# A change to a kernel

A Trainium2 kernel in raw Bass for eight cores. Each change is traced through the code before it is run; then its result is given, and at the end why.

## The inputs

From the reference program:

~~~python
D_MODEL = 1024
BATCH = 8
SEQ = 4096
DEPTH = 1
D_MIX = 2 * D_MODEL
GMLP_WIDTH = D_MIX // 2
GMLP_HEAD_DIM = 128
GMLP_HEADS = GMLP_WIDTH // GMLP_HEAD_DIM
GMLP_CHUNK = 128
SSD_WIDTH = D_MIX - GMLP_WIDTH
SSD_HEAD_DIM = 64
SSD_HEADS = SSD_WIDTH // SSD_HEAD_DIM
SSD_GROUPS = 2
SSD_STATE = 128
SSD_CHUNK = 128
CONV_WIDTH = 5
CONV_CH = SSD_WIDTH + 2 * SSD_GROUPS * SSD_STATE
DT_MIN = 1e-3
DT_MAX = 1e-1
IN_COLS = 2 * GMLP_WIDTH + SSD_WIDTH + CONV_CH + 2 * SSD_HEADS
IN_SPLITS = [2 * GMLP_WIDTH, 2 * GMLP_WIDTH + SSD_WIDTH, 2 * GMLP_WIDTH + SSD_WIDTH + CONV_CH]
N_EGROUPS = 4
EXPERTS_PER_GROUP = 8
N_EXPERTS = N_EGROUPS * EXPERTS_PER_GROUP
TOP_K_IN_GROUP = 2
D_EXPERT = D_MODEL // 4
N_MOD = 6
EPS = 1e-6
kernel_name = 'hymba_gmlp_ssd_hiermoe_adaln_encoder'
def setup_inputs(seed: int = 0) -> dict:
    key = jax.random.key(seed)
    ks = jax.random.split(key, 32)
    nrm = jax.random.normal
    L = DEPTH
    def gain(k, shape):
        return 1.0 + 0.01 * nrm(k, shape, jnp.float32)
    def small(k, shape):
        return 0.01 * nrm(k, shape, jnp.float32)
    dt = jnp.exp(jax.random.uniform(ks[14], (L, SSD_HEADS)) * (math.log(DT_MAX) - math.log(DT_MIN)) + math.log(DT_MIN))
    dt_bias_f = dt + jnp.log(-jnp.expm1(-dt))
    dt2 = jnp.exp(jax.random.uniform(ks[15], (L, SSD_HEADS)) * (math.log(DT_MAX) - math.log(DT_MIN)) + math.log(DT_MIN))
    dt_bias_b = dt2 + jnp.log(-jnp.expm1(-dt2))
    return {
        'x': nrm(ks[0], (BATCH, SEQ, D_MODEL), jnp.float32),
        'c': nrm(ks[1], (BATCH, D_MODEL), jnp.float32),
        'w_ada': nrm(ks[2], (L, D_MODEL, N_MOD * D_MODEL), jnp.float32) * D_MODEL ** -0.5,
        'b_ada': small(ks[3], (L, N_MOD * D_MODEL)),
        'norm1_g': gain(ks[4], (L, D_MODEL)),
        'w_in': nrm(ks[5], (L, D_MODEL, IN_COLS), jnp.float32) * D_MODEL ** -0.5,
        'b_in': small(ks[6], (L, IN_COLS)),
        'gmlp_ln_g': gain(ks[7], (L, GMLP_WIDTH)),
        'gmlp_ln_b': small(ks[8], (L, GMLP_WIDTH)),
        'gmlp_w_s': nrm(ks[9], (L, GMLP_HEADS, GMLP_CHUNK, GMLP_CHUNK), jnp.float32) * GMLP_CHUNK ** -0.5,
        'gmlp_b_s': gain(ks[10], (L, GMLP_HEADS, GMLP_CHUNK)),
        'gmlp_out_g': gain(ks[11], (L, GMLP_WIDTH)),
        'conv_w': nrm(ks[12], (L, CONV_WIDTH, CONV_CH), jnp.float32) * CONV_WIDTH ** -0.5,
        'conv_b': small(ks[13], (L, CONV_CH)),
        'a_log_f': jnp.log(jax.random.uniform(ks[16], (L, SSD_HEADS), jnp.float32, 1.0, 16.0)),
        'a_log_b': jnp.log(jax.random.uniform(ks[17], (L, SSD_HEADS), jnp.float32, 1.0, 16.0)),
        'dt_bias_f': dt_bias_f,
        'dt_bias_b': dt_bias_b,
        'd_skip': gain(ks[18], (L, SSD_HEADS)),
        'ssd_norm_g': gain(ks[19], (L, SSD_WIDTH)),
        'w_out': nrm(ks[20], (L, D_MIX, D_MODEL), jnp.float32) * D_MIX ** -0.5,
        'norm2_g': gain(ks[21], (L, D_MODEL)),
        'w_router_g': nrm(ks[22], (L, D_MODEL, N_EGROUPS), jnp.float32) * D_MODEL ** -0.5,
        'b_router_g': small(ks[23], (L, N_EGROUPS)),
        'w_router_e': nrm(ks[24], (L, N_EGROUPS, D_MODEL, EXPERTS_PER_GROUP), jnp.float32) * D_MODEL ** -0.5,
        'b_router_e': small(ks[25], (L, N_EGROUPS, EXPERTS_PER_GROUP)),
        'w1': nrm(ks[26], (L, N_EXPERTS, D_MODEL, D_EXPERT), jnp.float32) * D_MODEL ** -0.5,
        'w3': nrm(ks[27], (L, N_EXPERTS, D_MODEL, D_EXPERT), jnp.float32) * D_MODEL ** -0.5,
        'w2': nrm(ks[28], (L, N_EXPERTS, D_EXPERT, D_MODEL), jnp.float32) * D_EXPERT ** -0.5,
        'final_g': gain(ks[29], (D_MODEL,)),
    }
~~~

## The kernel

This version passes the check below. Parts that the changes do not touch are left out, as marked.

~~~python
import contextlib
import numpy as np
import ml_dtypes
import concourse.bass as bass
import concourse.mybir as mybir
from concourse.bass_utils import run_bass_kernel_spmd
F32 = mybir.dt.float32
BF16 = mybir.dt.bfloat16
I32 = mybir.dt.int32
ALU = mybir.AluOpType
AF = mybir.ActivationFunctionType
AX = mybir.AxisListType
# ... lines 13 to 22 left out
        self.sem, self.n = sem, 0
    def up(self):
        self.n += 1
        return self.sem, 1
class Again:
    def __init__(self, sem, base, step):
        self.sem, self.base, self.step = sem, base, step
# ... lines 30 to 43 left out
def bcl(ap, shape):
    return ap.unsqueeze(2).to_broadcast(list(shape))
def bcm(ap, shape):
    return ap.unsqueeze(1).to_broadcast(list(shape))
def flat(t):
    return t[:].rearrange("p a b -> p (a b)")
def build_nc(S):
    TL, CPT = 512, 4
    NT, NCH = S // TL, S // 128
    NTL = (2 * S - 32) // 128 + 32
    LB = NCH - 1
# ... lines 55 to 66 left out
    w_in = din("w_in", [D, 4640])
# ... lines 68 to 103 left out
    P = Area(nc, lo, nc.sbuf_top)
    cbf = P.take("cbf_t", [128, 3 * 128 + 2 * 512], BF16)
    ident_bf, ones_bf, SL_bf = [cbf[:, i * 128:(i + 1) * 128] for i in range(3)]
    mk = [cbf[:, 384:896], cbf[:, 896:1408]]
    cf = P.take("cf_t", [128, 4, 128], F32)
    ident_f, ones_f, U_f, L_f = [cf[:, i, :] for i in range(4)]
# ... lines 110 to 120 left out
    E_F = P.take("E_F", [128, NCH, 16], F32)
    dec_F = P.take("dec_F", [128, NCH, 16], F32)
# ... lines 123 to 130 left out
    A = Area(nc, a0, a0 + 49664)
# ... lines 132 to 135 left out
    K = Area(nc, D0.hi, nc.sbuf_top)
    winx = A.take("winx", [128, 8, 1568], BF16)
    hT = [A.take("hT%d" % i, [128, 8, TL], BF16) for i in range(2)]
    xnb = [A.take("xnb%d" % i, [128, D], BF16) for i in range(4)]
# ... lines 140 to 144 left out
    pre = [D0.take("pre0", [128, 12, TL + 4], BF16), K.take("pre1", [128, 12, TL + 4], BF16), D2.take("pre2", [128, 12, TL + 4], BF16)]
    xs = [K.take("xs%d" % i, [128, 16, 64], BF16) for i in range(2)]
    Bt = [K.take("Bt%d" % i, [128, 256], BF16) for i in range(2)]
# ... lines 148 to 150 left out
    xw = K.take("xw", [128, 16, 64], BF16)
    cbk = [K.take("cbk%d" % i, [128, D], BF16) for i in range(2)]
    scT = [K.take("scT%d" % i, [128, 2, 128], BF16) for i in range(2)]
    dw = K.take("dw", [128, 9, CPT * 32], F32)
    E_B = K.take("E_B", [128, 3, CPT, 16], F32)
    W_B = K.take("W_B", [128, 3, CPT, 16], F32)
    dec_B = K.take("dec_B", [128, 3, CPT, 16], F32)
    sp = K.take("sp", [128, CPT, 2, 3, 16], BF16)
# ... lines 159 to 165 left out
    carry = K.take("carry", [128, 16, 64], F32)
# ... lines 167 to 209 left out
    ytm = K.take("ytm", [128, 16, 64], F32)
    xw2 = K.take("xw2", [128, 16, 64], BF16)
    cyf = K.take("cyf", [128, 16, 64], F32)
    cyb = [K.take("cyb%d" % i, [128, D], BF16) for i in range(2)]
    yTa = K.take("yTa", [128, 8, 128], BF16)
    yTb = [K.take("yTb%d" % i, [128, 8, 128], BF16) for i in range(2)]
# ... lines 216 to 244 left out
    PS = es.enter_context(nc.psum_tensor("PS", [128, 8 * 512], F32))
    def bk(b, n=1):
        return PS[:, b * 512:(b + n) * 512]
# ... lines 248 to 251 left out
    p_xT, p_md, p_pj, p_cv, p_raw, p_cs, p_ct, p_gt = [sem("p_" + i) for i in "xT md pj cv raw cs ct gt".split()]
    p_bs, p_xs, p_E, p_y, p_yo, p_S, p_fin = [sem("p_" + i) for i in "bs xs E y yo S fin".split()]
    a_c, a_sq, a_ev, a_cv, a_sc, a_E, a_cb, a_sp, a_dx, a_dg = [sem("a_" + i) for i in "c sq ev cv sc E cb sp dx dg".split()]
    v_q, v_ab, v_md, v_xn, v_hT, v_ed, v_raw, v_na, v_da, v_w, v_sp, v_ct, v_gt = \
        [sem("v_" + i) for i in "q ab md xn hT ed raw na da w sp ct gt".split()]
    v_xs, v_xw, v_y, v_yo, v_ca, v_g, v_jb = [sem("v_" + i) for i in "xs xw y yo ca g jb".split()]
    g_ms = sem("g_ms")
    d_c, d_c2, d_sel, d_tok, d_modr, d_cs, d_z, d_wc = [sem("d_" + i) for i in "c c2 sel tok modr cs z wc".split()]
    d_x, d_ada, d_wx, d_jb, d_wo = sems("d_x", 4), sems("d_ada", 6), sems("d_wx", 3), sems("d_jb", 2), sems("d_wo", 2)
# ... lines 261 to 268 left out
    JL = [STEPS[k] for k in sorted(STEPS)]
    JN = {j: i for i, j in enumerate(JL)}
    FIN = {1: 0, 4: 1, 5: 2, 6: 3}
    def sl_of(s):
        return slice(2 + (3 - s) * 128, 2 + (4 - s) * 128)
    def pe_backward(e):
        e.wait_ge(d_c, 96)
        e.wait_ge(v_xn, 4)
        for kp in range(4):
            pb = bk(kp).bitcast(BF16)
            for k2 in range(2):
                for c4 in range(4):
                    k = kp * 2 + k2
                    ins = e.transpose(out=pb[:, k2 * 512 + c4 * 128:k2 * 512 + (c4 + 1) * 128], in_=xnb[c4][:, k * 128:(k + 1) * 128],
                                      identity=ident_bf)
# ... lines 284 to 317 left out
        def emat(i, q):
            n, s = i // 4, i % 4
            if q == 0:
                e.wait_ge(v_gt, n + 1)
            e.wait_ge(d_RR[q], 16 * (i + 1))
            for d in range(2):
                if q > 0:
                    e.wait_ge(a_E, 8 * i + 2 * (q - 1) + d + 1)
                elif s > 0:
                    e.wait_ge(a_E, 8 * (i - 1) + 6 + d + 1)
                e.matmul(bk(2 + d), lhsT=gT[n % 2][:, (3 - s) * 2 + d, :], rhs=RR[:, d, q * 512:(q + 1) * 512], start=True, stop=False)
                e.matmul(bk(2 + d), lhsT=ident_bf, rhs=mk[d], start=False, stop=True).then_inc(p_E, 1)
        def ymat(i):
            n, s = i // 4, i % 4
            pr, sl = pre[n % 3], sl_of(s)
            e.wait_ge(v_g, 2 * i + 2)
            if i < LB:
                e.wait_ge(v_ca, i + 1)
            for j in range(8):
                e.matmul(bk(6, 2)[:, j * 128:(j + 1) * 128], lhsT=pr[:, j, sl], rhs=Ddiag[:, j, :], start=True, stop=False)
                for h in (2 * j, 2 * j + 1):
# ... lines 339 to 451 stand in the diff
                    if p + 1 < NT:
                        e.wait_ge(v_hT, 8 * (p + 1) + 8)
                    elif n >= 0:
                        e.wait_ge(a_sc, i + 1)
                    pb = bk(5).bitcast(BF16)
                    for c4 in range(4):
                        for d in range(2):
                            ins = e.transpose(out=pb[0:48, (c4 * 2 + d) * 128:(c4 * 2 + d + 1) * 128], in_=gp[:, c4, d].rearrange("p a h -> p (a h)"),
                                              identity=ident_bf)
                    ins.then_inc(p_gt, 1)
                if g == 8 and p in FIN:
                    e.wait_ge(v_jb, JN["row", FIN[p], 7] + 1)
                    if n >= 0:
                        e.wait_ge(v_ca, i + 1)
# ... lines 466 to 473 left out
    def act_backward(e):
# ... lines 475 to 478 left out
        def square(n, s):
            e.wait_ge(d_x[s], 16 * (n + 1))
            if 4 * n + s > 0:
                e.wait_ge(a_sq, 4 * n + s)
            e.activation(out=junk[:], in_=xin[s][:], func=AF.Square, accum_out=st[n % 2][:, s:s + 1]).then_inc(a_sq, 1)
# ... lines 484 to 501 left out
        def expo(i, q):
            for d in range(2):
                e.wait_ge(p_E, 8 * i + 2 * q + d + 1)
                if d == 0 and q == 0 and i >= 2:
                    e.wait_ge(p_y, i - 1)
                if d == 1 and i >= 1 and q % 2 == 0:
                    e.wait_ge(v_g, 2 * (i - 1) + q // 2 + 1)
                o = Ef[i % 2] if d == 0 else Eb
                e.activation(out=o[:, q * 4:(q + 1) * 4, :].rearrange("p h l -> p (h l)"), in_=bk(2 + d), func=AF.Exp).then_inc(a_E, 1)
        for p in range(NT + 2):
            n = p - 2
            for s in range(4):
                i = 4 * n + s
                if n >= 0:
                    e.wait_ge(p_bs, i + 1)
                    if i >= 2:
                        e.wait_ge(v_g, 2 * i - 2)
                    e.activation(out=flat(scT[i % 2]), in_=bk(5)[:, 256:512], func=AF.Copy)
                    if i >= 2:
                        e.wait_ge(p_S, i - 1)
                        e.wait_ge(d_B[i % 2], 16 * (i // 2))
                    e.activation(out=Bt[i % 2][:], in_=bk(5).bitcast(BF16)[:, 0:256], func=AF.Copy).then_inc(a_sc, 1)
                    expo(i, 0)
# ... lines 525 to 545 stand in the diff
                    e.activation(out=dw[:, 2, :], in_=dw[:, 2, :], func=AF.Exp).then_inc(a_sp, 1)
                    e.wait_ge(a_sp, 2 * p + 1)
                    e.activation(out=dw[:, 2, :], in_=dw[:, 2, :], func=AF.Ln, bias=1.0, scale=1.0).then_inc(a_sp, 1)
                if p < NT and s == 1:
                    t0 = 4 * (NT - 1 - p)
                    cs4, tot4 = [dw[:, k, :].rearrange("p (c h) -> p c h", h=32) for k in (4, 5)]
                    e.wait_ge(v_w, p + 1)
                    e.activation(out=dw[:, 7, :], in_=dw[:, 1, :], func=AF.Ln)
                    e.activation(out=dw[:, 6, :], in_=dw[:, 6, :], func=AF.Exp)
                    e.activation(out=dec_F[:, t0:t0 + 4, :], in_=tot4[:, :, 0:16], func=AF.Exp)
# ... lines 556 to 561 stand in the diff
                    e.wait_ge(p_cv, 12 * (p - 1) + g + 1)
                    e.activation(out=pre[(p - 1) % 3][:, j, 2:2 + TL], in_=bk(g % 4), func=AF.Silu, bias=convb_t[:, j:j + 1],
                                 scale=1.0).then_inc(a_cv, 1)
# ... lines 565 to 582 left out
    def dve_backward(v, Q):
# ... lines 584 to 597 left out
        def hTev(n, kp, bank):
            v.wait_ge(p_xT, 4 * n + kp + 1)
            if n >= 2 and kp == 0:
                v.wait_ge(d_hT[n % 2], 64 * (n // 2))
            for k2 in range(2):
                k = 2 * kp + k2
                v.tensor_scalar(out=hT[n % 2][:, k, :], in0=bk(bank).bitcast(BF16)[:, k2 * 512:(k2 + 1) * 512], scalar1=G1[:, k:k + 1],
                                scalar2=modc[:, k:k + 1], op0=ALU.mult, op1=ALU.add).then_inc(v_hT, 1)
# ... lines 606 to 629 left out
        for kp in range(4):
# ... lines 631 to 656 left out
        def dt_tail(p, s):
            t0 = 4 * (NT - 1 - p)
            if s == 0:
                v.wait_ge(v_raw, p + 1)
                if p > 0:
                    v.wait_ge(a_dx, p)
                v.tensor_scalar(out=m_, in0=dt_, scalar1=0.0, scalar2=None, op0=ALU.max).then_inc(*Q.up())
                v.wait_ge(Q.sem, Q.n)
                v.scalar_tensor_tensor(out=na, in0=m_, scalar=-2.0, in1=dt_, op0=ALU.mult, op1=ALU.add).then_inc(v_na, 1)
            if s == 2:
                v.wait_ge(a_dx, p + 1)
                v.tensor_tensor(out=W_F[:, t0:t0 + 4, :], in0=v3(w_)[:, :, 0:16], in1=v3(dt_)[:, :, 0:16], op=ALU.mult).then_inc(*Q.up())
                v.tensor_tensor(out=W_B[:, p % 3], in0=v3(w_)[:, :, 16:32], in1=v3(dt_)[:, :, 16:32], op=ALU.mult).then_inc(*Q.up())
                v.tensor_tensor(out=g_, in0=g_, in1=cs, op=ALU.subtract).then_inc(*Q.up())
                r4 = r_.rearrange("p (c d h) -> p c d h", d=2, h=16)
                for src, tile in ((cs, sp), (g_, gp)):
                    s4 = src.rearrange("p (c d h) -> p c d h", d=2, h=16)
                    v.wait_ge(Q.sem, Q.n)
                    v.tensor_copy(out=tile[:, :, :, 0, :], in_=s4).then_inc(*Q.up())
                    v.wait_ge(Q.sem, Q.n)
                    v.tensor_tensor(out=r4, in0=s4, in1=tile[:, :, :, 0, :], op=ALU.subtract).then_inc(*Q.up())
                    v.wait_ge(Q.sem, Q.n)
                    v.tensor_copy(out=tile[:, :, :, 1, :], in_=r4).then_inc(*Q.up())
                    v.wait_ge(Q.sem, Q.n)
                    v.tensor_tensor(out=tile[:, :, :, 2, :], in0=r4, in1=tile[:, :, :, 1, :], op=ALU.subtract).then_inc(
                        *(Q.up() if tile is sp else (v_sp, 1)))
        def job(key):
# ... lines 684 to 700 left out
            if j[0] == "wo":
# ... lines 702 to 704 left out
                v.scalar_tensor_tensor(out=wob[kc % 2][:], in0=b[:], scalar=ngc[:, kc:kc + 1], in1=acc[:], op0=ALU.mult, op1=ALU.mult).then_inc(v_jb, 1)
        def gated(i, g):
            hs = slice(g * 8, g * 8 + 8)
            v.wait_ge(a_E, 8 * i + 4 * g + 4)
            v.wait_ge(a_sc, i + 1)
            v.tensor_tensor(out=Ef[i % 2][:, hs, :], in0=Ef[i % 2][:, hs, :], in1=Eb[:, hs, :], op=ALU.add).then_inc(*Q.up())
            v.wait_ge(Q.sem, Q.n)
            v.tensor_tensor(out=Ef[i % 2][:, hs, :], in0=Ef[i % 2][:, hs, :], in1=bcm(scT[i % 2][:, g, :], [128, 8, 128]), op=ALU.mult).then_inc(v_g, 1)
        def y_add(i):
            v.wait_ge(p_y, i + 1)
            if i == 0:
                v.tensor_copy(out=yt[0][:], in_=bk(6, 2)).then_inc(v_y, 1)
# ... lines 717 to 782 stand in the diff
                v.wait_ge(p_gt, p + 1)
                if p == 0:
                    v.wait_ge(g_ms, 1)
                v.tensor_copy(out=gT[p % 2][0:48].rearrange("p c l -> p (c l)"), in_=bk(5).bitcast(BF16)[0:48, 0:1024]).then_inc(v_gt, 1)
            if (p, 4, 0) in STEPS:
                job(STEPS[p, 4, 0])
        gated(LB, 1)
        y_add(LB)
    pieces = []
    for n in range(32):
        for h in range(2):
            pieces.append((wc_d[n * 128:(n + 1) * 128, h * 2048:(h + 1) * 2048], w13p[n * 128:(n + 1) * 128, h * 2048:(h + 1) * 2048]))
# ... lines 795 to 807 stand in the diff
        for k in range(NPB):
            g.wait_ge(v_xs, k + 3)
            g.dma_start(out=pieces[k][0], in_=pieces[k][1]).then_inc(d_wc, 16)
    def sp_backward(q):
# ... lines 812 to 820 left out
        for k in range(8):
            if k >= 6:
                q.wait_ge(v_ab, k - 5)
            q.dma_start(out=adab[k % 6][:], in_=w_ada[k * 128:(k + 1) * 128, 0:2048]).then_inc(d_ada[k % 6], 16)
# ... lines 825 to 830 stand in the diff
            q.dma_start(out=gT[d][48:51].rearrange("p c l -> p (c l)"), in_=sel_d[48:51, 0:1024]).then_inc(d_sel, 16)
        q.dma_start(out=tok_d.rearrange("(p n) o -> p (n o)", p=128), in_=flat(carry)[:, 0:32 * S // 128]).then_inc(d_tok, 16)
        for s in range(4):
            q.wait_ge(v_xn, s + 1)
            xload(1, s)
        def jload(L):
            if L >= len(JL):
                return
            if L >= 2:
                q.wait_ge(v_jb, L - 1)
# ... lines 841 to 924 left out
    p_z, p_u, p_v, p_Tb, p_Ta, p_mx, p_op, p_Th, p_lg, p_rt = [sem("p_" + i) for i in "z u v Tb Ta mx op Th lg rt".split()]
    a_z, a_gu, a_gv, a_sv, a_sb, a_sg, a_s1, a_cy, a_ya, a_h2 = [sem("a_" + i) for i in "z gu gv sv sb sg s1 cy ya h2".split()]
    v_yt, v_cf, v_x2, v_R, v_yb, v_vn, v_Tb, v_Ta, v_yz, v_mx, v_g2, v_x1, v_h2, v_lg, v_sl, v_rp, v_ix = \
        [sem("v_" + i) for i in "yt cf x2 R yb vn Tb Ta yz mx g2 x1 h2 lg sl rp ix".split()]
    g_f = sem("g_f")
    d_wz, d_wl, d_f, d_f2, d_f3, d_tk = [sem("d_" + i) for i in "wz wl f f2 f3 tk".split()]
    d_h, d_xr, d_x1 = sems("d_h", 3), sems("d_xr", 3), sems("d_x1", 3)
# ... lines 932 to 934 left out
    NO = NCH - 1
    def upto(c):
        return max(0, min(c, NCH))
    def pe_forward(e):
        e.wait_ge(d_f, 6 * 16)
        e.wait_ge(v_ct, NT)
        for h in range(8):
            ins = e.matmul(bk(4)[:, h:h + 1], lhsT=gt[:, h * 128:(h + 1) * 128], rhs=ones_f[:, 0:1], start=True, stop=True)
        ins.then_inc(p_md, 1)
        def gproj(c, seg, b, done):
            for n in range(2):
                c0 = seg * 1024 + n * 512
                for k in range(8):
                    e.matmul(bk(b + n), lhsT=hTc[c % 3][:, k, :], rhs=wz[:, k, c0:c0 + 512], start=(k == 0), stop=False)
                ins = e.matmul(bk(b + n), lhsT=e0[:], rhs=bias3[:, seg, n * 512:(n + 1) * 512], start=False, stop=True)
# ... lines 950 to 955 stand in the diff
                ins = e.matmul(bk(6 + g), lhsT=BCc[c % 2][:, 0, g * 128:(g + 1) * 128],
                               rhs=xw2[:, g * 8:(g + 1) * 8, :].rearrange("p h d -> p (h d)"), start=True, stop=True)
            ins.then_inc(p_S, 1)
        def transp8(src, b, done):
            pb = bk(b).bitcast(BF16)
            for k in range(8):
                ins = e.transpose(out=pb[:, k * 128:(k + 1) * 128], in_=src[:, k * 128:(k + 1) * 128], identity=ident_bf)
            ins.then_inc(done, 1)
        for f in range(NCH + 4):
            a1, a2, a3 = 0 <= f - 1 < NCH, 0 <= f - 2 < NCH, 0 <= f - 3 < NCH
# ... lines 966 to 971 stand in the diff
                    e.wait_ge(a_h2, upto(f - 3))
                    e.wait_ge(v_lg, upto(f - 3))
                    if f < 4:
                        e.wait_ge(v_Tb, f - 1)
                        e.wait_ge(v_Ta, upto(f - 2))
                    for g in range(2):
# ... lines 978 to 991 stand in the diff
                if f == 0:
                    smat(0)
            if a1:
                if f < NCH:
                    e.wait_ge(v_yt, f)
                else:
                    e.wait_ge(a_h2, upto(f - 3))
                e.wait_ge(v_yb, f)
                transp8(yb, 4, p_Tb)
            if a2:
                e.wait_ge(a_ya, f - 1)
                e.wait_ge(v_lg, upto(f - 3))
                transp8(ya, 5, p_Ta)
# ... lines 1005 to 1014 left out
            if f >= 7 and f % 4 == 3:
                r = (f - 7) // 4
                e.wait_ge(v_sl, r + 1)
                e.wait_ge(v_Tb, upto(f))
                e.wait_ge(a_h2, upto(f - 3))
# ... lines 1020 to 1026 left out
                ins.then_inc(p_rt, 1)
            if a2:
# ... lines 1029 to 1040 stand in the diff
            if a3:
                e.wait_ge(v_h2, f - 2)
                e.wait_ge(v_Tb, upto(f))
# ... lines 1044 to 1046 left out
            if f < NCH:
                e.wait_ge(a_gu, f + 1)
                gproj(f, 1, 2, p_v)
            if a3:
                e.wait_ge(a_h2, f - 2)
                e.wait_ge(v_Ta, upto(f - 1))
# ... lines 1053 to 1055 left out
    def act_forward(e):
# ... lines 1057 to 1059 left out
        for f in range(NCH + 4):
            a1, a2, a3 = 0 <= f - 1 < NCH, 0 <= f - 2 < NCH, 0 <= f - 3 < NCH
# ... lines 1062 to 1108 left out
    def dve_forward(v, Q):
        v3 = lambda t: t[:].rearrange("p (h d) -> p h d", d=128)
        h3 = lambda ap: ap.rearrange("p (h d) -> p h d", d=64)
        def xw2op(c):
            v.wait_ge(d_xl[c % 2], 16 * (c // 2 + 1))
            if c > 0:
                v.wait_ge(p_S, NO + c)
            v.tensor_tensor(out=xw2[:], in0=xsc[c % 2][:], in1=bcl(W_F[:, c, :], [128, 16, 64]), op=ALU.mult).then_inc(v_x2, 1)
# ... lines 1117 to 1137 left out
        def own():
            v.wait_ge(Q.sem, Q.n)
# ... lines 1140 to 1150 left out
        def router_a(r):
            c0 = 4 * r
# ... lines 1153 to 1178 left out
        def router_b(r):
            c0 = 4 * r
# ... lines 1181 to 1191 left out
            for k, oh in ((0, 7), (1, 9)):
# ... lines 1193 to 1195 left out
                v.tensor_reduce(out=t1(k), in_=T(oh), axis=AX.X, op=ALU.add).then_inc(*Q.up())
                own()
# ... lines 1198 to 1211 stand in the diff
                v.wait_ge(a_sg, upto(f - 1))
                v.wait_ge(a_s1, upto(f - 2))
                if a1:
# ... lines 1215 to 1219 left out
                    own()
                    v.tensor_scalar(out=S_[:, 0:1], in0=S_[:, 6:7], scalar1=R_[:, 6:7], scalar2=1.0 / D, op0=ALU.add,
# ... lines 1222 to 1227 stand in the diff
                v.tensor_tensor(out=R_[:, 7:8], in0=R_[:, 5:6], in1=R_[:, 0:1], op=ALU.mult).then_inc(*Q.up())
                v.wait_ge(p_Tb, f - 1)
# ... lines 1230 to 1238 left out
            if f < NCH - 1:
                v.wait_ge(p_S, NO + f + 1)
                if f == 0:
                    v.tensor_copy(out=flat(cyf), in_=bk(6, 2)).then_inc(v_cf, 1)
# ... lines 1243 to 1248 stand in the diff
                if c >= 2:
                    v.wait_ge(d_h2[c % 2], 16 * (c // 2))
# ... lines 1251 to 1262 stand in the diff
                if f > 0:
                    v.wait_ge(v_yt, f)
                    v.tensor_tensor(out=y_[:], in0=y_[:], in1=ytm[:], op=ALU.add).then_inc(*Q.up())
                    own()
                v.wait_ge(a_z, f + 1)
                v.tensor_tensor(out=flat(y_), in0=flat(y_), in1=zs[:], op=ALU.mult).then_inc(v_yz, 1)
            if a1:
                v.wait_ge(p_mx, f)
                v.wait_ge(a_ya, f - 1)
                v.tensor_tensor(out=gt[:], in0=bk(6, 2), in1=flat(CB), op=ALU.add).then_inc(v_mx, 1)
                v.wait_ge(v_mx, f)
                v.wait_ge(a_gu, f)
                v.tensor_tensor(out=gt[:], in0=gt[:], in1=gu[(f - 1) % 2][:], op=ALU.mult).then_inc(v_g2, 1)
            if f >= 7 and f % 4 == 3:
# ... lines 1277 to 1284 stand in the diff
                v.wait_ge(d_xr[c % 3], 16 * (c // 3 + 1))
                v.tensor_tensor(out=xr[c % 3][:], in0=bk(0, 2), in1=xr[c % 3][:], op=ALU.add).then_inc(v_x1, 1)
# ... lines 1287 to 1448 left out
        def own():
            v.wait_ge(Q.sem, Q.n)
# ... lines 1451 to 1748 left out
def prep_inputs(inp, b):
# ... lines 1750 to 1753 left out
    S = m["x"].shape[0]
# ... lines 1755 to 1801 left out
def kernel(**inputs):
    x = np.asarray(inputs["x"])
    B, S, _ = x.shape
    if S not in _NC_CACHE:
# ... lines 1806 to 1820 left out
~~~

## The check

Each version is built for the chip and then run in the instruction-level simulator with its race detector on. The run must end, and the outputs must be finite and agree with the reference within bounds. A version can fail by a data race, a semaphore race, a deadlock, NaN or inf, wrong values, a read of memory that it has not written, or a refusal by the build. The simulator fills memory that was never written with NaN and refuses most reads of bytes that still belong to an earlier tile.

## Change 1, to the kernel above

~~~diff
--- before.py
+++ after.py
@@ -339,113 +339,147 @@
                     ins = e.matmul(bk(6, 2)[:, h * 64:(h + 1) * 64], lhsT=Ef[i % 2][:, h, :], rhs=xs[i % 2][:, h, :], start=False,
                                    stop=(h == 2 * j + 1))
             ins.then_inc(p_y, 1)
+        def bsmat(p, s):
+            n = p - 2
+            i, sl, pr = 4 * n + s, sl_of(s), pre[n % 3]
+            if s == 0:
+                e.wait_ge(a_cv, 12 * n + 4)
+                if p - 1 < NT:
+                    e.wait_ge(v_gt, p)
+            elif p + 1 < NT:
+                e.wait_ge(v_hT, 8 * (p + 1) + 2 * s)
+            if i > 0:
+                e.wait_ge(a_sc, i)
+            pb = bk(5).bitcast(BF16)
+            for g in range(2):
+                e.transpose(out=pb[:, g * 128:(g + 1) * 128], in_=pr[:, 8 + g, sl], identity=ident_bf)
+            for g in range(2):
+                ins = e.matmul(bk(5)[:, 256 + g * 128:256 + (g + 1) * 128], lhsT=pr[:, 8 + g, sl], rhs=pr[:, 10 + g, sl], start=True, stop=True)
+            ins.then_inc(p_bs, 1)
+        def xsmat(p, s):
+            n = p - 2
+            i, sl, pr = 4 * n + s, sl_of(s), pre[n % 3]
+            if s == 0:
+                e.wait_ge(a_cv, 12 * n + 12)
+                if p - 1 < NT:
+                    e.wait_ge(v_ct, p)
+            if i > 0:
+                e.wait_ge(v_xs, i)
+            if s == 1 and p < NT:
+                e.wait_ge(v_raw, p + 1)
+            if s == 2 and p < NT:
+                e.wait_ge(v_w, p + 1)
+            pb = bk(4).bitcast(BF16)
+            for j in range(8):
+                ins = e.transpose(out=pb[:, j * 128:(j + 1) * 128], in_=pr[:, j, sl], identity=ident_bf)
+            ins.then_inc(p_xs, 1)
+        def yofmat(i):
+            n, s = i // 4, i % 4
+            e.wait_ge(a_cb, i)
+            e.wait_ge(v_y, i)
+            for g in range(2):
+                ins = e.matmul(bk(6 + g), lhsT=pre[n % 3][:, 10 + g, sl_of(s)], rhs=cbk[i % 2][:, g * 512:(g + 1) * 512], start=True, stop=True)
+            ins.then_inc(p_yo, 1)
+        def smat_b(p, i):
+            e.wait_ge(a_sc, i + 1)
+            e.wait_ge(v_xw, i + 1)
+            if i > 0:
+                e.wait_ge(v_yo, i)
+            else:
+                e.wait_ge(v_jb, JN["bias", 0] + 1)
+            for g in range(2):
+                ins = e.matmul(bk(6 + g), lhsT=Bt[i % 2][:, g * 128:(g + 1) * 128],
+                               rhs=xw[:, g * 8:(g + 1) * 8, :].rearrange("p h d -> p (h d)"), start=True, stop=True)
+            ins.then_inc(p_S, 1)
+        def xnmat(p, kp, i):
+            if kp == 0:
+                e.wait_ge(v_xn, 4 * (p + 1) + 4)
+            if i >= 0:
+                e.wait_ge(a_sc, i + 1)
+            elif kp > 0:
+                e.wait_ge(v_hT, 8 * (p + 1) + 2 * kp)
+            elif p == 1:
+                e.wait_ge(v_gt, 1)
+            pb = bk(5).bitcast(BF16)
+            for k2 in range(2):
+                for c4 in range(4):
+                    k = kp * 2 + k2
+                    ins = e.transpose(out=pb[:, k2 * 512 + c4 * 128:k2 * 512 + (c4 + 1) * 128], in_=xnb[c4][:, k * 128:(k + 1) * 128],
+                                      identity=ident_bf)
+            ins.then_inc(p_xT, 1)
+        def dtmat(p, s, i):
+            if i >= 0:
+                e.wait_ge(v_xs, i + 1)
+            if s == 0:
+                if p == 0:
+                    e.wait_ge(v_md, 1)
+                    e.wait_ge(d_wx[2], 16)
+                elif p == 1:
+                    e.wait_ge(v_ct, 1)
+                for c4 in range(4):
+                    for k in range(8):
+                        ins = e.matmul(bk(4)[:, c4 * 32:(c4 + 1) * 32], lhsT=hT[p % 2][:, k, c4 * 128:(c4 + 1) * 128], rhs=winx[:, k, 1536:1568],
+                                       start=(k == 0), stop=(k == 7))
+                ins.then_inc(p_raw, 1)
+            if s == 1:
+                e.wait_ge(v_da, p + 1)
+                d3 = dw[:, 3, :].rearrange("p (c h) -> p c h", h=32)
+                o3 = bk(4)[:, 0:128].rearrange("p (c h) -> p c h", h=32)
+                e.matmul(o3[:, :, 0:16], lhsT=U_f, rhs=d3[:, :, 0:16], start=True, stop=True)
+                e.matmul(o3[:, :, 16:32], lhsT=L_f, rhs=d3[:, :, 16:32], start=True, stop=True)
+                e.matmul(bk(4)[:, 128:256], lhsT=ones_f, rhs=dw[:, 3, :], start=True, stop=True).then_inc(p_cs, 1)
+            if s == 3:
+                e.wait_ge(v_sp, p + 1)
+                pb = bk(4).bitcast(BF16)
+                for c4 in range(4):
+                    ins = e.transpose(out=pb[0:96, c4 * 128:(c4 + 1) * 128], in_=sp[:, c4].rearrange("p d a h -> p (d a h)"), identity=ident_bf)
+                ins.then_inc(p_ct, 1)
         for p in range(NT + 2):
             n = p - 2
-            pr = pre[n % 3]
             for s in range(4):
-                i, sl = 4 * n + s, sl_of(s)
+                i = 4 * n + s
                 if n >= 0:
-                    if s == 0:
-                        e.wait_ge(a_cv, 12 * n + 12)
-                        if p - 1 < NT:
-                            e.wait_ge(v_gt, p)
-                    elif p + 1 < NT:
-                        e.wait_ge(v_hT, 8 * (p + 1) + 2 * s)
-                    if i > 0:
-                        e.wait_ge(a_sc, i)
-                    pb = bk(5).bitcast(BF16)
-                    for g in range(2):
-                        e.transpose(out=pb[:, g * 128:(g + 1) * 128], in_=pr[:, 8 + g, sl], identity=ident_bf)
-                    for g in range(2):
-                        ins = e.matmul(bk(5)[:, 256 + g * 128:256 + (g + 1) * 128], lhsT=pr[:, 8 + g, sl], rhs=pr[:, 10 + g, sl], start=True, stop=True)
-                    ins.then_inc(p_bs, 1)
-                    if i > 0:
-                        e.wait_ge(v_xs, i)
-                    if s == 0 and p - 1 < NT:
-                        e.wait_ge(v_ct, p)
-                    if s == 1 and p < NT:
-                        e.wait_ge(v_raw, p + 1)
-                    if s == 2 and p < NT:
-                        e.wait_ge(v_w, p + 1)
-                    pb = bk(4).bitcast(BF16)
-                    for j in range(8):
-                        ins = e.transpose(out=pb[:, j * 128:(j + 1) * 128], in_=pr[:, j, sl], identity=ident_bf)
-                    ins.then_inc(p_xs, 1)
-                    emat(i, 0)
+                    bsmat(p, s)
+                    if s > 0:
+                        xsmat(p, s)
+                        emat(i, 0)
                 if p < NT:
                     proj(p, 3 * s)
                 if n >= 0:
-                    if i > 0:
-                        if s == 0 and p - 1 in FIN:
-                            e.wait_ge(v_jb, JN["bias", FIN[p - 1]] + 1)
+                    if s == 0:
+                        xsmat(p, s)
+                        emat(i, 0)
+                        if i > 0:
+                            if p - 1 in FIN:
+                                e.wait_ge(v_jb, JN["bias", FIN[p - 1]] + 1)
+                            ymat(i - 1)
+                        emat(i, 1)
+                    else:
+                        emat(i, 1)
                         ymat(i - 1)
-                    emat(i, 1)
-                    if i > 0:
-                        e.wait_ge(a_cb, i)
-                        e.wait_ge(v_y, i)
-                        for g in range(2):
-                            ins = e.matmul(bk(6 + g), lhsT=pr[:, 10 + g, sl], rhs=cbk[i % 2][:, g * 512:(g + 1) * 512], start=True, stop=True)
-                        ins.then_inc(p_yo, 1)
                 if p < NT:
                     proj(p, 3 * s + 1)
-                if p + 1 < NT:
-                    e.wait_ge(v_xn, 4 * (p + 1) + 4)
-                    if n >= 0:
-                        e.wait_ge(a_sc, i + 1)
-                    elif s > 0:
-                        e.wait_ge(v_hT, 8 * (p + 1) + 2 * s)
-                    elif p == 1:
-                        e.wait_ge(v_gt, 1)
-                    pb = bk(5).bitcast(BF16)
-                    for k2 in range(2):
-                        for c4 in range(4):
-                            k = s * 2 + k2
-                            ins = e.transpose(out=pb[:, k2 * 512 + c4 * 128:k2 * 512 + (c4 + 1) * 128], in_=xnb[c4][:, k * 128:(k + 1) * 128],
-                                              identity=ident_bf)
-                    ins.then_inc(p_xT, 1)
-                if n >= 0 and p < NT and s != 2:
-                    e.wait_ge(v_xs, i + 1)
-                if p < NT and s == 0:
-                    if p == 0:
-                        e.wait_ge(v_md, 1)
-                        e.wait_ge(d_wx[2], 16)
-                    elif p == 1:
-                        e.wait_ge(v_ct, 1)
-                    for c4 in range(4):
-                        for k in range(8):
-                            ins = e.matmul(bk(4)[:, c4 * 32:(c4 + 1) * 32], lhsT=hT[p % 2][:, k, c4 * 128:(c4 + 1) * 128], rhs=winx[:, k, 1536:1568],
-                                           start=(k == 0), stop=(k == 7))
-                    ins.then_inc(p_raw, 1)
-                if p < NT and s == 1:
-                    e.wait_ge(v_da, p + 1)
-                    d3 = dw[:, 3, :].rearrange("p (c h) -> p c h", h=32)
-                    o3 = bk(4)[:, 0:128].rearrange("p (c h) -> p c h", h=32)
-                    e.matmul(o3[:, :, 0:16], lhsT=U_f, rhs=d3[:, :, 0:16], start=True, stop=True)
-                    e.matmul(o3[:, :, 16:32], lhsT=L_f, rhs=d3[:, :, 16:32], start=True, stop=True)
-                    e.matmul(bk(4)[:, 128:256], lhsT=ones_f, rhs=dw[:, 3, :], start=True, stop=True).then_inc(p_cs, 1)
-                if p < NT and s == 3:
-                    e.wait_ge(v_sp, p + 1)
-                    pb = bk(4).bitcast(BF16)
-                    for c4 in range(4):
-                        ins = e.transpose(out=pb[0:96, c4 * 128:(c4 + 1) * 128], in_=sp[:, c4].rearrange("p d a h -> p (d a h)"), identity=ident_bf)
-                    ins.then_inc(p_ct, 1)
                 if n >= 0:
-                    if i < LB:
-                        e.wait_ge(a_sc, i + 1)
-                        e.wait_ge(v_xw, i + 1)
-                        if i > 0:
-                            e.wait_ge(v_yo, i)
-                        elif p - 1 in FIN:
-                            e.wait_ge(v_jb, JN["bias", 0] + 1)
-                        for g in range(2):
-                            ins = e.matmul(bk(6 + g), lhsT=Bt[i % 2][:, g * 128:(g + 1) * 128],
-                                           rhs=xw[:, g * 8:(g + 1) * 8, :].rearrange("p h d -> p (h d)"), start=True, stop=True)
-                        ins.then_inc(p_S, 1)
                     emat(i, 2)
+                    if i > 0:
+                        yofmat(i)
+                if 0 < p < NT - 1:
+                    xnmat(p, s, i)
+                if p == 0 and s >= 2:
+                    xnmat(p, 2 * s - 4, i)
+                if p < NT and s != 2:
+                    dtmat(p, s, i)
+                if n >= 0 and s < 3:
+                    emat(i, 3)
                 if p < NT:
                     proj(p, 3 * s + 2)
+                if p == 0 and s >= 2:
+                    xnmat(p, 2 * s - 3, i)
                 if n >= 0:
-                    emat(i, 3)
+                    if s == 3:
+                        emat(i, 3)
+                    if i < LB:
+                        smat_b(p, i)
             i = 4 * n + 3
             for g in range(12):
                 if g == 4 and p < NT:
@@ -525,21 +559,23 @@
                 if p < NT:
                     evict(p, 3 * s)
                 if n >= 0:
+                    if i > 0:
+                        e.wait_ge(v_ca, i)
+                        if i >= 2:
+                            e.wait_ge(p_yo, i - 2)
+                        e.activation(out=cbk[i % 2][:], in_=flat(carry), func=AF.Copy).then_inc(a_cb, 1)
                     expo(i, 1)
                 if p < NT:
                     evict(p, 3 * s + 1)
                 if n >= 0:
                     expo(i, 2)
+                    if s < 3:
+                        expo(i, 3)
                 if p < NT:
                     evict(p, 3 * s + 2)
-                if n >= 0:
+                if n >= 0 and s == 3:
                     expo(i, 3)
-                    if i < LB:
-                        e.wait_ge(v_ca, i + 1)
-                        if i >= 1:
-                            e.wait_ge(p_yo, i - 1)
-                        e.activation(out=cbk[(i + 1) % 2][:], in_=flat(carry), func=AF.Copy).then_inc(a_cb, 1)
-                if p + 2 < NT:
+                if 0 < p < NT - 2:
                     square(p + 2, s)
                 if p < NT and s == 0:
                     e.wait_ge(v_na, p + 1)
@@ -556,6 +592,9 @@
                     e.activation(out=dec_B[:, p % 3], in_=tot4[:, :, 16:32], func=AF.Exp)
                     e.activation(out=E_F[:, t0:t0 + 4, :], in_=cs4[:, :, 0:16], func=AF.Exp)
                     e.activation(out=E_B[:, p % 3], in_=cs4[:, :, 16:32], func=AF.Exp).then_inc(a_dx, 1)
+            if p == 0:
+                for s in range(4):
+                    square(2, s)
             if 1 <= p <= NT:
                 for g in range(12):
                     j = (g + 8) % 12
@@ -717,66 +756,80 @@
             else:
                 v.wait_ge(v_yo, i)
                 v.tensor_tensor(out=yt[i % 2][:], in0=bk(6, 2), in1=yt[i % 2][:], op=ALU.add).then_inc(v_y, 1)
+        def carry_add(i):
+            v.wait_ge(p_S, i + 1)
+            if i == 0:
+                v.wait_ge(d_tok, 16)
+                v.tensor_copy(out=flat(carry), in_=bk(6, 2)).then_inc(v_ca, 1)
+            else:
+                v.wait_ge(Q.sem, Q.n)
+                v.tensor_tensor(out=flat(carry), in0=flat(carry), in1=bk(6, 2), op=ALU.add).then_inc(v_ca, 1)
+        def edges(p):
+            v.wait_ge(a_ev, 12 * p + 12)
+            R = pre[p % 3][:, :, TL + 2:TL + 4]
+            if p == 0:
+                v.memset(R, 0.0).then_inc(*Q.up())
+            else:
+                v.tensor_copy(out=R, in_=pre[(p - 1) % 3][:, :, 2:4]).then_inc(*Q.up())
+                v.tensor_copy(out=pre[(p - 1) % 3][:, :, 0:2], in_=pre[p % 3][:, :, TL:TL + 2]).then_inc(v_ed, 1)
         for p in range(NT + 2):
             n = p - 2
             r = n % 3
             for s in range(4):
                 i, c4 = 4 * n + s, 3 - s
+                if n >= 0 and s > 0:
+                    carry_add(i - 1)
                 if p < NT and s == 1:
                     dt_head(p)
                 if n >= 0:
-                    if i > 0:
-                        gated(i - 1, 1)
                     v.wait_ge(p_xs, i + 1)
                     if i >= 2:
                         v.wait_ge(p_y, i - 1)
                         v.wait_ge(d_xs[i % 2], 16 * (i // 2))
                     v.tensor_copy(out=flat(xs[i % 2]), in_=bk(4).bitcast(BF16)).then_inc(v_xs, 1)
+                    if s > 0:
+                        gated(i - 1, 1)
                     if i < LB:
                         v.wait_ge(v_xs, i + 1)
                         if i > 0:
                             v.wait_ge(p_S, i)
                         v.tensor_tensor(out=xw[:], in0=xs[i % 2][:], in1=bcl(W_B[:, r, c4, :], [128, 16, 64]), op=ALU.mult).then_inc(v_xw, 1)
-                        if i > 0:
-                            v.wait_ge(a_cb, i)
-                            v.tensor_tensor(out=carry[:], in0=carry[:], in1=bcl(dec_B[:, r, c4, :], [128, 16, 64]), op=ALU.mult).then_inc(*Q.up())
                     if i > 0:
                         y_add(i - 1)
+                        if i < LB:
+                            v.wait_ge(a_cb, i)
+                            v.wait_ge(v_ca, i)
+                            v.tensor_tensor(out=carry[:], in0=carry[:], in1=bcl(dec_B[:, r, c4, :], [128, 16, 64]), op=ALU.mult).then_inc(*Q.up())
+                    gated(i, 0)
+                    if i > 0:
                         v.wait_ge(p_yo, i)
                         if i >= 2:
                             v.wait_ge(d_y[i % 2], 16 * (i // 2))
                         v.tensor_tensor(out=yt[i % 2][:].rearrange("p (h d) -> p h d", d=64), in0=bk(6, 2).rearrange("p (h d) -> p h d", d=64),
                                         in1=bcl(E_B[:, r, c4, :], [128, 16, 64]), op=ALU.mult).then_inc(v_yo, 1)
-                if p + 1 < NT:
+                if 0 < p < NT - 1:
                     hTev(p + 1, s, 5)
+                if p == 0 and s >= 2:
+                    hTev(1, 2 * s - 4, 5)
                 if p < NT:
                     dt_read(p, s)
-                if n >= 0 and i < LB:
-                    v.wait_ge(p_S, i + 1)
-                    if i == 0:
-                        v.wait_ge(d_tok, 16)
-                        v.tensor_copy(out=flat(carry), in_=bk(6, 2)).then_inc(v_ca, 1)
-                    else:
-                        v.wait_ge(Q.sem, Q.n)
-                        v.tensor_tensor(out=flat(carry), in0=flat(carry), in1=bk(6, 2), op=ALU.add).then_inc(v_ca, 1)
+                if p == 0 and s >= 2:
+                    hTev(1, 2 * s - 3, 5)
+                if p < NT and s == 0:
+                    dt_tail(p, s)
                 if (p, s, 0) in STEPS:
                     job(STEPS[p, s, 0])
-                if n >= 0:
-                    gated(i, 0)
-                if p < NT:
+                if p < NT and s == 3:
+                    edges(p)
+                if p < NT and s > 0:
                     dt_tail(p, s)
                 if (p, s, 1) in STEPS:
                     job(STEPS[p, s, 1])
-            if p < NT:
-                v.wait_ge(a_ev, 12 * p + 12)
-                R = pre[p % 3][:, :, TL + 2:TL + 4]
-                if p == 0:
-                    v.memset(R, 0.0).then_inc(*Q.up())
-                else:
-                    v.tensor_copy(out=R, in_=pre[(p - 1) % 3][:, :, 2:4]).then_inc(*Q.up())
-                    v.tensor_copy(out=pre[(p - 1) % 3][:, :, 0:2], in_=pre[p % 3][:, :, TL:TL + 2]).then_inc(v_ed, 1)
-            elif p == NT:
+            if p == NT:
                 v.memset(pre[(p - 1) % 3][:, :, 0:2], 0.0).then_inc(v_ed, 1)
+            if n >= 0 and 4 * n + 3 < LB:
+                carry_add(4 * n + 3)
+                gated(4 * n + 3, 1)
             if p + 2 < NT:
                 front(p + 2)
             if p < NT:
@@ -795,13 +848,17 @@
         pieces.append((wc_d[n * 128:(n + 1) * 128, 4096:6144], w2p[n * 128:(n + 1) * 128, :]))
     NPB = 28
     def pool_backward(g):
+        def wxload(q):
+            c0, c1 = ((0, 512), (512, 1024), (1024, 1568))[q]
+            g.dma_start(out=winx[:, :, c0:c1], in_=w_in[:, 3072 + c0:3072 + c1].rearrange("(k p) c -> p k c", p=128)).then_inc(d_wx[q], 16)
+        wxload(0)
         g.memset(flat(RR).bitcast(F32), 0.0).then_inc(g_ms, 1)
         for i in range(2):
             ins = g.memset(flat(gT[i]).bitcast(F32), 0.0)
         g.memset(flat(carry), FAR).then_inc(g_ms, 1)
-        g.wait_ge(d_ada[5], 16)
-        for q, (c0, c1) in enumerate(((0, 512), (512, 1024), (1024, 1568))):
-            g.dma_start(out=winx[:, :, c0:c1], in_=w_in[:, 3072 + c0:3072 + c1].rearrange("(k p) c -> p k c", p=128)).then_inc(d_wx[q], 16)
+        g.wait_ge(d_ada[1], 32)
+        wxload(1)
+        wxload(2)
         for k in range(8):
             g.wait_ge(a_ev, 12 + 3 * k)
             g.dma_start(out=wz_d[k * 128:(k + 1) * 128, :], in_=w_in[k * 128:(k + 1) * 128, 0:3072]).then_inc(d_z, 16)
@@ -825,6 +882,7 @@
             if k == 1:
                 for s in range(4):
                     xload(0, s)
+        q.wait_ge(d_ada[1], 32)
         q.wait_ge(g_ms, 2)
         for d in range(2):
             q.dma_start(out=RR[0:48, d, :], in_=sel_d[0:48, :]).then_inc(d_sel, 16)
@@ -950,6 +1008,7 @@
             ins.then_inc(done, 1)
         def smat(c):
             e.wait_ge(v_x2, c + 1)
+            e.wait_ge(v_cf, c)
             e.wait_ge(d_bc[c % 2], 32 * (c // 2 + 1))
             e.wait_ge(v_mx, upto(c - 1))
             for g in range(2):
@@ -966,6 +1025,14 @@
             if f == 0:
                 e.wait_ge(v_md, 2)
             if f < NCH:
+                if 0 < f < NCH - 1:
+                    smat(f)
+                if f == 0:
+                    e.wait_ge(d_wz, 128)
+                    e.wait_ge(g_f, 1)
+                e.wait_ge(d_h[f % 3], 16 * (f // 3 + 1))
+                e.wait_ge(v_x1, upto(f - 2))
+                gproj(f, 2, 0, p_z)
                 if f > 0:
                     e.wait_ge(d_bc[f % 2], 32 * (f // 2 + 1))
                     e.wait_ge(a_cy, f)
@@ -978,14 +1045,6 @@
                         ins = e.matmul(bk(4 + g), lhsT=BCc[f % 2][:, 1, g * 128:(g + 1) * 128], rhs=cyb[f % 2][:, g * 512:(g + 1) * 512],
                                        start=True, stop=True)
                     ins.then_inc(p_yo, 1)
-                if 0 < f < NCH - 1:
-                    smat(f)
-                if f == 0:
-                    e.wait_ge(d_wz, 128)
-                    e.wait_ge(g_f, 1)
-                e.wait_ge(d_h[f % 3], 16 * (f // 3 + 1))
-                e.wait_ge(v_x1, upto(f - 2))
-                gproj(f, 2, 0, p_z)
                 if f > 0:
                     e.wait_ge(a_gv, f)
                 gproj(f, 0, 2, p_u)
@@ -1029,12 +1088,13 @@
                 if f == 2:
                     e.wait_ge(d_wl, 256)
                 e.wait_ge(v_Tb, f - 1)
-                e.wait_ge(v_Ta, f - 1)
                 if f < NCH:
                     e.wait_ge(a_z, f + 1)
                 e.wait_ge(v_x1, f - 2)
                 for n in range(2):
                     for q, kc in enumerate(list(range(8, 16)) + list(range(8))):
+                        if n == 0 and q == 8:
+                            e.wait_ge(v_Ta, f - 1)
                         l = yTa[:, kc, :] if kc < 8 else yTb[f % 2][:, kc - 8, :]
                         ins = e.matmul(bk(n), lhsT=l, rhs=wout3[:, kc, n * 512:(n + 1) * 512], start=(q == 0), stop=(q == 15))
                 ins.then_inc(p_op, 1)
@@ -1198,14 +1258,12 @@
                 v.tensor_copy(out=idx_all[:, c0:c0 + 4, k], in_=t1(k)).then_inc(*(Q.up() if k == 0 else (v_ix, 1)))
         for f in range(NCH + 4):
             a1, a2, a3 = 0 <= f - 1 < NCH, 0 <= f - 2 < NCH, 0 <= f - 3 < NCH
-            if 1 <= f < NCH:
-                v.wait_ge(p_yo, NO + f)
-                own()
-                v.tensor_tensor(out=ytm[:], in0=h3(bk(4, 2)), in1=bcl(E_F[:, f, :], [128, 16, 64]), op=ALU.mult).then_inc(v_yt, 1)
-                if f < NCH - 1:
-                    v.wait_ge(a_cy, f)
-                    v.tensor_tensor(out=cyf[:], in0=cyf[:], in1=bcl(dec_F[:, f, :], [128, 16, 64]), op=ALU.mult).then_inc(*Q.up())
-                    ncarry = Q.n
+            if f + 1 < NCH - 1:
+                xw2op(f + 1)
+            if 1 <= f < NCH - 1:
+                v.wait_ge(a_cy, f)
+                v.tensor_tensor(out=cyf[:], in0=cyf[:], in1=bcl(dec_F[:, f, :], [128, 16, 64]), op=ALU.mult).then_inc(*Q.up())
+                ncarry = Q.n
             if 1 <= f < NCH + 3:
                 S_, R_ = ST[(f - 1) % 2], RS[f % 2]
                 v.wait_ge(a_sv, upto(f))
@@ -1222,6 +1280,10 @@
                                     op1=ALU.mult).then_inc(*Q.up())
                 root(v, Q, rtn[:, 0, :], rtn[:, 1, :], rtn[:, 2, :], S_[:, 0:5], R_[:, 0:5], neps[:], (v_R, 1))
                 v.wait_ge(v_R, f)
+            if 1 <= f < NCH:
+                v.wait_ge(p_yo, NO + f)
+                own()
+                v.tensor_tensor(out=ytm[:], in0=h3(bk(4, 2)), in1=bcl(E_F[:, f, :], [128, 16, 64]), op=ALU.mult).then_inc(v_yt, 1)
             if a1:
                 yf = flat(yv[(f - 1) % 2])
                 R_ = RS[f % 2]
@@ -1243,6 +1305,12 @@
                 else:
                     v.wait_ge(Q.sem, ncarry)
                     v.tensor_tensor(out=flat(cyf), in0=flat(cyf), in1=bk(6, 2), op=ALU.add).then_inc(v_cf, 1)
+            if a1:
+                v.wait_ge(p_Tb, f)
+                v.tensor_copy(out=flat(yTb[(f - 1) % 2]), in_=bk(4).bitcast(BF16)).then_inc(v_Tb, 1)
+            if a2:
+                v.wait_ge(p_Ta, f - 1)
+                v.tensor_copy(out=flat(yTa), in_=bk(5).bitcast(BF16)).then_inc(v_Ta, 1)
             if a3:
                 c = f - 3
                 h_, x_ = h2[c % 2], xr[c % 3]
@@ -1251,12 +1319,6 @@
                 v.scalar_tensor_tensor(out=h_[:], in0=x_[:], scalar=RS[f % 2][:, 4:5], in1=G2_bc[:], op0=ALU.mult, op1=ALU.mult).then_inc(*Q.up())
                 own()
                 v.tensor_tensor(out=h_[:], in0=h_[:], in1=sh2_bc[:], op=ALU.add).then_inc(v_h2, 1)
-            if a1:
-                v.wait_ge(p_Tb, f)
-                v.tensor_copy(out=flat(yTb[(f - 1) % 2]), in_=bk(4).bitcast(BF16)).then_inc(v_Tb, 1)
-            if a2:
-                v.wait_ge(p_Ta, f - 1)
-                v.tensor_copy(out=flat(yTa), in_=bk(5).bitcast(BF16)).then_inc(v_Ta, 1)
             if f < NCH:
                 y_ = yv[f % 2]
                 v.wait_ge(d_yl[f % 2], 16 * (f // 2 + 1))
@@ -1277,8 +1339,6 @@
                 v.wait_ge(p_rt, (f - 7) // 4 + 1)
                 own()
                 v.tensor_copy(out=rp[:], in_=bk(4)[:, 0:160]).then_inc(v_rp, 1)
-            if f + 1 < NCH - 1:
-                xw2op(f + 1)
             if a2:
                 c = f - 2
                 v.wait_ge(p_op, c + 1)
~~~

### Trace

1. Diff in order.
 - PE backward: the inline body becomes `bsmat`, `xsmat`, `yofmat`, `smat_b`, `xnmat`, `dtmat`. The `a_cv` wait splits into 12n+4 and 12n+12. At s=0 `proj` goes before `xsmat`, `ymat` follows `emat(i,1)` for s>0, and tile 1's transposes move to p=0, s=2..3. Banks 2 to 7.
 - ACT: the carry cast to `cbk` moves to before `expo(i,1)` of the next i; `expo(i,3)` moves; the squares of tile 2 go after the s loop of p=0.
 - DVE backward: `carry_add` and `edges` become functions, and `gated`, the carry decay and `hTev` move.
 - Pool and SP: the `winx` loads are split; waits become `d_ada[1]` at 32.
 - PE forward: `smat` gains a `v_cf` wait and goes first; z projection before yo; the `v_Ta` wait moves to q==8.
 - DVE forward: `xw2op` and the `cyf` decay move to the top, `ytm` after the root, `yTb`/`yTa` copies before h2.

2. Can `d_ada[1]` reach 32? The load loop is k=0..7 with `d_ada[k % 6]`, so k=1 and k=7 both add 16, giving 32. k=7 waits `v_ab` 2, which needs no `winx`. SP's `g_ms` 2 comes from Pool memsets placed before Pool's own new wait, so no cycle forms.

3. `bsmat` at s=0 reads `pr[:, 8..11]`. ACT's conv loop has `j = (g + 8) % 12`, so g=0..3 produce j=8..11, and count 12n+4 covers them. Bank 5: `v_gt` p covers the gT transposes of p-1, and `a_sc` i covers the preceding bs pair. For s>0, `v_hT` 8(p+1)+2s covers `xnmat` of s-1. Complete.

4. Transposes at p=0: s=2 does kp 0 then 1, s=3 does 2 then 3. `xnmat` waits `v_hT` 8+2kp for kp>0, and `v_xn` 8 for kp=0. DVE calls `hTev(1, 0..3)` in the same order around `dt_read`. Between kp=2 and kp=3, PE does `dtmat(0,3)`, needing `v_sp` 1 from `dt_tail(0,2)`, which precedes DVE's s=3. No cycle. p=1 keeps `v_gt` 1 at kp=0.

5. Carry chain, i=1: DVE `carry_add(0)` waits `p_S` 1; `v_ca` becomes 1. ACT casts into `cbk[1]` on `v_ca` 1 and makes `a_cb` 1; the decay waits `a_cb` 1 and `v_ca` 1. `yofmat(1)` waits `a_cb` 1 and `v_y` 1. At i=2 `cbk[0]` has had no reader. At i=3 ACT waits `p_yo` 1, the reader of `cbk[1]`. Casts run i=1..LB, 31 of them, as earlier. `carry_add` covers 4n..4n+2 inside s>0 and 4n+3 < LB at the tile's end, so `v_ca` also ends at 31.

6. Banks 6 and 7, middle i: `smat_b(i-1)`, read by `carry_add(i-1)`; `ymat(i-1)` waits `v_ca` i; `y_add(i-1)`; `yofmat(i)` waits `v_y` i; the E_B product; `smat_b(i)` waits `v_yo` i. Each write follows the last read. At i=0 the bias job wait stays.

7. Cycle hunt, s>0: DVE order is `carry_add(i-1)`, xs, `gated(i-1,1)`, xw, `y_add(i-1)`, decay, `gated(i,0)`, E_B. PE does `xsmat(i)` before `ymat(i-1)`, which needs `v_g` 2i. `emat(i,1)` needs `expo(i,0)`, whose `v_g` 2i-1 was supplied by `gated(i-1,0)`. `gated(i,0)` needs `expo(i,1)`, behind a cast needing only `v_ca` i and `p_yo` i-2. `expo(i,2)` needs `v_g` 2i, already given. At s=0 `gated(i-1,1)` has run at the preceding tile's end. It closes.

8. `edges` in s=3 waits `a_ev` 12p+12. PE reaches `proj(p, 11)` after `dtmat(p, 3)`, and `v_sp` was given at s=2. ACT evicts 11 before `expo(i,3)` at s=3, and PE issues `emat(i,3)` after that projection. Orders match. For s<3 both engines put q=3 before the third projection.

9. Can `proj(p, 0)` meet conv data still in bank 0? Conv tile g sits in `bk(g % 4)`, so g=8 is in bank 0 and g=9 in bank 1. Before, PE waited 12n+12 ahead of `proj(p, 0)`; now only 12n+4 stands there, with 12n+12 in the later `xsmat`. Whether it matters depends on `proj`'s bank and own waits, in lines left out. `emat(i,0)` at s=0, banks 2 and 3, is behind `xsmat`'s 12n+12 and is safe. The printed lines show no collision, but they do not exclude one.

10. Bank 4: `xsmat` waits `v_ct` p, `v_raw` p+1 and `v_w` p+1 at s=0, 1, 2, plus `v_xs` i; `dtmat` waits `v_xs` i+1. Covered.

11. Squares for p=0 run after ACT's s loop; `front(2)` at DVE's end of p=0 needs them, and ACT's s loop needs nothing from `front(2)`. The first square still waits `d_x`.

12. Forward `smat(f)`: `v_cf` f and `v_mx` f-1 both come from DVE trip f-1, protecting banks 6 and 7. `xw2op(f+1)` at the top of trip f waits `p_S` NO+f+1, from `smat(f)` at the top of PE trip f, which needs `v_x2` f+1 from trip f-1. At f=0, `smat(0)` follows only projections. SP's order for the `d_xl` load is in lines left out.

13. `cyf` decay waits `a_cy` f; its add waits `ncarry`. `ytm` still waits `p_yo` NO+f and its own queue. `yTa` is rewritten at trip f after DVE waited `p_op` f-2 at trip f-1, so its previous reader is done. In the output matmul q==8 is kc=0, the first `yTa` read, and `v_Ta` stands there. For yo at f>=4, PE trip f-1 had waited `v_Tb` f-1 and `v_Ta` f-2, and with yo's own waits for `a_h2` f-3 and `v_lg` f-3 banks 4 and 5 are free.

14. Weighing: counts and cycles close on the printed lines. The riskiest new access is `proj(p, 0)` ahead of the full `a_cv` wait; a fault there would be a bank race, but its deciding lines are unseen. Second is the earlier `xw2op`, whose `p_S` wait is closed by `smat(f)` standing first in the PE trip. The carry reordering is closed by `v_ca` i and `a_cb` i. The forecast is a pass, with a data race as the main alternative.

Verdict before the run: it passes the check (chance of passing: 62 in 100).

### Result

The version passed the check. It also gave the right result on a Trainium2 chip.

## Why change 1 passed

A near version failed with a data race:

~~~text
PsumBankConflict: PSUM bank conflict (core 0): PE WRITE(PS) and the earlier DVE READ(PS) both use PSUM bank 6, partitions 0-31, and nothing orders them: the earlier instruction is DVE instruction #741 and engine PE is only synchronized with DVE instructions through #740.
Prior Instruction I-18174 : DVE TensorCopy out=[dt.float32@cyf_171_set:[[1024, 128], [1, 1024]]] in=[dt.float32@PS_set+3072:[[4096, 128], [1, 1024]]]  update:S[v_cf]++1
[cut]
~~~

From that version to this one:

~~~diff
--- before.py
+++ after.py
@@ -1009,4 +1009,5 @@
         def smat(c):
             e.wait_ge(v_x2, c + 1)
+            e.wait_ge(v_cf, c)
             e.wait_ge(d_bc[c % 2], 32 * (c // 2 + 1))
             e.wait_ge(v_mx, upto(c - 1))
~~~

The exposed place is forward `smat(1)`, which overwrites banks 6 and 7 with chunk 1's state. Chunk 0's state is still to be read there by `v.tensor_copy(out=flat(cyf), in_=bk(6, 2)).then_inc(v_cf, 1)`.

In the earlier kernel `smat(f)` followed `e.wait_ge(a_cy, f)` in PE's stream. `xw2op(f + 1)` also stood late in the DVE trip, so `v_x2` 2 was issued after that copy. The change moves `smat(f)` above the `a_cy` wait and `xw2op(f + 1)` to the top of the trip. `v_x2` 2 now precedes the copy, and `e.wait_ge(v_mx, upto(c - 1))` asks for 0 at c=1. The ordering is restored by `e.wait_ge(v_cf, c)`, which at c=1 waits for the copy's own increment.

The near version lacks only that line. Its message names the copy (`PS_set+3072`, so bank 6, `update:S[v_cf]++1`) as DVE #741, with PE synchronized only through #740. #740 is likely `xw2op(1)`, which comes just before the copy; the message as printed identifies neither it nor the PE write. The PE write follows from the one differing line: the added wait stands only in `smat` and first asks for more than 0 at c=1, so it could not mend a write before `smat(1)`, and any later write would come after `smat(1)` itself. The rule is the Trainium skill's PSUM page: accesses by two engines to one bank and quadrant need a semaphore between them. The message reports the same conflict.

The trace in hindsight. The forecast was right. Step 12 decided it by citing `v_cf` f, but it did not see that this line alone covers f=1, and step 14 named other risks.

Step 12 is false in "`v_cf` f and `v_mx` f-1 both come from DVE trip f-1": at f=1 the `v_mx` wait is 0, and trip 0 has `a1` false and makes no `v_mx` increment. Its "`smat(0)` follows only projections" holds only inside trip 0: eight `p_md` matmuls into `bk(4)` stand before the loop.

Steps 2 and 11 rest partly on left-out lines (`v_ab`, `front`). Step 9 left `proj(p, 0)` open; the simulator reported no race there, and separately the chip gave the right result.

To carry over. When a PSUM write is moved ahead of a wait, or the operation behind another of its waits is moved earlier, check at the first trip that some remaining wait is met only after the last read of that bank, since an offset count such as `upto(c - 1)` can ask for 0.
